# A change to a kernel

A Trainium2 kernel in raw Bass. Each change is traced through the code before it is run; then its result is given, and at the end why.

## The inputs

From the reference program:

~~~python
D_MODEL = 1024
BATCH = 1
SEQ = 256
DEPTH = 1
M_HEADS = 4
M_HEAD_DIM = 128
M_WIDTH = M_HEADS * M_HEAD_DIM
M_CONV = 4
M_CHUNK = 64
A_HEADS = 8
A_HEAD_DIM = 64
A_WIDTH = A_HEADS * A_HEAD_DIM
MOBA_BLOCK = 256
MOBA_TOPK = 3
Q_BLOCK = 64
ROPE_THETA = 10000.0
D_FF = ((8 * D_MODEL + 3 * 256 - 1) // (3 * 256)) * 256
N_MOD = 6
IN_SPLITS = (M_WIDTH, M_WIDTH, M_WIDTH, M_WIDTH, M_HEADS, M_HEADS, A_WIDTH, A_WIDTH, A_WIDTH, D_MODEL, D_MODEL)
D_IN = 4 * M_WIDTH + 2 * M_HEADS + 3 * A_WIDTH + 2 * D_MODEL
F_GATE_OFFSET = 4 * M_WIDTH + M_HEADS
RMS_EPS = 1e-6
POOL_WINDOWS = (2, 4, 8, 16)
N_POOL_GROUPS = len(POOL_WINDOWS)
POOL_GROUP_DIM = D_MODEL // 8
POOL_WIDTH = N_POOL_GROUPS * POOL_GROUP_DIM
SSD_WIDTH = D_MODEL
SSD_HEAD_DIM = 64
SSD_HEADS = SSD_WIDTH // SSD_HEAD_DIM
SSD_GROUPS = 2
HEADS_PER_GROUP = SSD_HEADS // SSD_GROUPS
SSD_STATE = 128
SSD_CONV = 4
SSD_CHUNK = 128
CONV_DIM = SSD_WIDTH + 2 * SSD_GROUPS * SSD_STATE
PEER_HEADS = 8
D_KEY = 256
def setup_inputs(seed=0):
    out = dict(first_inputs(seed))
    for name, value in second_inputs(seed + 1).items():
        if name != "x":
            out[name + "_2"] = value
    return out
def setup_inputs(seed=0):
    import zlib
    import numpy as np
    out = dict(_drawn_inputs(seed))
    spreads = {}
    factors = {'ada_b': 2.704,
     'norm1_g': 8.0,
     'norm2_g': 7.099,
     'conv_b': 64.0,
     'm_norm_g': 8.0,
     'norm_mix_2': 6.003,
     'norm_ffn_2': 22.064,
     'pool_b_2': 8.0,
     'pool_scale_2': 3.61,
     'conv_b_2': 21.836,
     'd_skip_2': 200.0,
     'ssd_norm_2': 36.118,
     'norm_final_2': 25.711}
    for name, (base, spread) in spreads.items():
        noise = np.random.default_rng([zlib.crc32(name.encode()), seed]).standard_normal(out[name].shape)
        drawn = base * np.exp(spread * noise) if base else spread * noise
        out[name] = jnp.asarray(drawn.astype(out[name].dtype))
    for name, factor in factors.items():
        out[name] = (out[name] * factor).astype(out[name].dtype)
    return out
~~~

## The kernel

This version passes the check below. Parts that the changes do not touch are left out, as marked.

~~~python
from contextlib import ExitStack, contextmanager
import concourse.bass as bass
from concourse import mybir
F32 = mybir.dt.float32
F32R = mybir.dt.float32r
F16 = mybir.dt.float16
I32 = mybir.dt.int32
U32 = mybir.dt.uint32
ALU = mybir.AluOpType
ACT = mybir.ActivationFunctionType
AX = mybir.AxisListType
P = 128
T = 256
NT = T // P
D = 1024
KC = D // P
MH, MD = 4, 128
# ... lines 18 to 51 left out
SLOTS = 4
HALF = 512
RING_A = (("tok_v", 4), ("gates", 1), ("mixers", 40), ("ssq2", 1), ("gate", 22),
          ("ssq_both", 1), ("win2_pool", 4), ("win2_z", 8), ("ssd_decay", 16), ("x_scale", 1), ("ssq_ssd", 1), ("ssq_ffn", 1), ("query", 16),
          ("experts", 128))
RING_D = (("ssq1", 1), ("tok_qk", 4), ("qk", 8), ("attn_scores", 8), ("m_decay", 4), ("gate_cols", 1), ("m_scores", 4),
          ("m_out", 4), ("ymT", 4), ("proj", 16), ("wout", 8), ("up", 22), ("down", 4), ("dt", 1), ("xbc", 12), ("dt_cols", 1),
          ("xs_tok", 4), ("pool", 4), ("cb", 2), ("ssd", 8), ("wout2", 4), ("scores", 16), ("picksT", 4))
BANKS = 4
# ... lines 61 to 70 left out
    at, n = {}, 0
    for name, count in stages:
        at[name] = n
        n += count
    return at
A_AT, D_AT = starts(RING_A), starts(RING_D)
# ... lines 77 to 92 left out
    before = {c: c.n for c in per}
# ... lines 94 to 102 left out
        self.eng, self.sem, self.count = eng, sem, Count()
# ... lines 104 to 107 left out
class Fill:
    def __init__(self, pe, psum, ready, drained):
        self.pe, self.psum, self.ready, self.drained, self.count = pe, psum, ready, drained, Count()
    def bank(self):
        n = self.count.n
        self.count.n += 1
        assert n >= BANKS or self.count.loop is None
        if n >= BANKS:
            self.pe.wait_ge(self.drained, self.count.value(BANKS))
        return self.psum[:, n % BANKS, :]
    def full(self, ins):
        ins.then_inc(self.ready, 1)
class Empty:
    def __init__(self, eng, psum, ready, drained):
        self.eng, self.psum, self.ready, self.drained, self.count = eng, psum, ready, drained, Count()
    def bank(self):
        n = self.count.n
        self.count.n += 1
        self.eng.wait_ge(self.ready, self.count.value())
        return self.psum[:, n % BANKS, :]
    def free(self, ins, settle=False):
# ... lines 129 to 131 left out
def two_mixers_program(nc, x, c, c_2, pos, cols_in, bias_tok, pool_w, keys, ada, ada2, gates, tok, feat, proj,
                       wout, gateup, down, dt, win2, wout2, query, expert_down, expert_up, out):
    with ExitStack() as ctx:
        def sb(name, shape, dt=F32):
            return ctx.enter_context(nc.sbuf_tensor(name, shape, dt))
        sems = {}
        def sem(name):
            if name not in sems:
                sems[name] = ctx.enter_context(nc.semaphore(name))
            return sems[name]
        psA = ctx.enter_context(nc.psum_tensor("psA", [P, BANKS, 512], F32))
# ... lines 143 to 146 left out
        def at_place(name, at, n, dt=F32):
            return nc.alloc_sbuf_tensor_at(name, [P, n], dt, offset=map_at + 4 * at)
        RAW, HI, LO, X_AT, M_AT, H_AT, ARENA = 0, 4096, 6144, 8192, 10240, 12288, 16384
        raw = at_place("raw", RAW, SLOTS * 1024)
        w_hi = at_place("w_hi", HI, SLOTS * HALF, F32R)
        w_lo = at_place("w_lo", LO, SLOTS * HALF, F32R)
        xT = at_place("xT", X_AT, KC * T)[:, :].rearrange("p (k t) -> p k t", t=T)
# ... lines 154 to 158 left out
        ident = sb("ident", [P, P])
        ones = sb("ones", [P, P])
# ... lines 161 to 163 left out
        mods = sb("mods", [P, 2, 48])
        scale_cols = sb("scale_cols", [P, 2, KC])
        eps = sb("eps", [P, 1])
# ... lines 167 to 236 left out
        after = ADA_SLOTS * D + 2 * D
        keysT = part(arena, after, 16, NK)
        z2T = part(arena, after + 2048, 24, T)
        at = after + 2048 + 24 * T
# ... lines 241 to 250 left out
        xn2 = part(arena, at, KC, T)
# ... lines 252 to 276 left out
        r_i, r_f, r_abs, r_e, r_u, r_t, r_l, r_s = [row(i) for i in range(8)]
        rows_1 = psA[:, (A_AT["ssq_both"] + 1) % BANKS, :]
        rows_2 = psA[:, (A_AT["ssq_both"] + 2) % BANKS, :]
# ... lines 280 to 282 left out
        mx = part(small, 16, 16)
        nmx = part(small, 32, 16)
        sums = part(small, 48, 16)
        rsums = part(small, 64, 16)
        m_stat = part(small, 80, 5, NT * MH)
# ... lines 288 to 293 stand in the diff
        one_root = part(small, 233, 1)
# ... lines 295 to 302 stand in the diff
        iota_k = rms[:, P:2 * P]
        top_v = part(late, 0, NT * QH, TOPK)
        pick_a = part(late, 256, NT * QH, TOPK)
        pick_b = part(late, 512, NT * QH, TOPK)
        idx = part(late, 768, NT * QH, 2, TOPK)
# ... lines 308 to 320 left out
        GROUPS = 2
# ... lines 322 to 332 left out
        raw_full = [sem(f"raw_full{s}") for s in range(SLOTS)]
        ada_full = [sem(f"ada_full{s}") for s in range(2 * KC)]
        raw_first_full = [sem(f"raw_first_full{s}") for s in range(SLOTS)]
        hi_ready, lo_ready, half_used, ada_used = sem("hi_ready"), sem("lo_ready"), sem("half_used"), sem("ada_used")
        a_ready, a_drained = sem("a_ready"), sem("a_drained")
        d_ready, d_drained = sem("d_ready"), sem("d_drained")
        block = ctx.enter_context(nc.Block())
        @block.sync
        def _(sp):
# ... lines 342 to 345 left out
            for z in range(2):
                sp.dma_start(xT[:, 4 * z:4 * z + 4, :], x[:, 4 * z:4 * z + 4, :]).then_inc(sem(f"x_in{z}"), 16)
            units, adas = Count(), Count()
            def load(src, width=1024):
                n = units.n
                units.n += 1
                if n >= 2 * SLOTS:
                    v = 2 * (n - (SLOTS if n >= 3 * SLOTS else 2 * SLOTS)) + 2
                    sp.wait_ge(lo_ready, v if units.loop is None else units.loop * 2 + v)
                own_place = SLOTS <= n < 2 * SLOTS
                dst = (raw_first if own_place else raw)[:, n % SLOTS * 1024:(n % SLOTS + 1) * 1024]
                if width < 1024:
                    dst = dst.rearrange("p (a n) -> p a n", n=width)
# ... lines 359 to 365 left out
            def stream(src, n, beside=None):
                turns, rest = divmod(n, 4)
# ... lines 368 to 439 left out
        def _(pool):
# ... lines 441 to 451 left out
            halves = Count()
# ... lines 453 to 461 left out
            def sum_heads():
# ... lines 463 to 465 left out
                nc.gpsimd.tensor_tensor(xn2[:, 0, :], xn2[:, 0, :], xn2[:, 1, :], ALU.add).then_inc(sem("y_sums"), 1)
            for first, n in ((0, DVE_FIRST), (DVE_LAST, MIX_FIRST + 2 - DVE_LAST),
# ... lines 468 to 471 left out
                elif first:
                    pool.wait_ge(lo_ready, halves.n)
# ... lines 474 to 482 left out
            for j in range(2):
                nc.gpsimd.tensor_tensor(mT[:, j, :], U[:, KC + j, :], rinv[:, :], ALU.mult).then_inc(sem("y_first_pair"), 1)
        @block.scalar
        def _(act):
            A = Empty(act, psA, a_ready, a_drained)
# ... lines 488 to 495 left out
            nc.scalar.copy(bias_hi[rows, :], bias_rows[rows, 0:512]).then_inc(sem("bias_hi"), 1)
            halves = Count()
            def next_stage():
                next_stage.n += 1
            next_stage.n = 0
            def split_half():
                n = halves.n
                halves.n += 1
                if n >= SLOTS:
                    act.wait_ge(half_used, halves.value(SLOTS) + next_stage.n)
                if 8 <= n < 16 and n % 2 == 0:
                    act.wait_ge(raw_first_full[n // 2 % SLOTS], 16)
                elif n % 2 == 0:
                    at = 16 * (n // 8 + (1 if n < 8 else 0))
                    act.wait_ge(raw_full[n // 2 % SLOTS], at if halves.loop is None else halves.loop * 2 + at)
                nc.scalar.copy(w_hi[:, n % SLOTS * HALF:(n % SLOTS + 1) * HALF], raw_half(n)).then_inc(hi_ready, 1)
            def split(n_units=1):
                for _ in range(2 * n_units):
                    split_half()
            def table_of_roots():
                nc.scalar.activation(one_root, eps[:, 0:1], ACT.Sqrt)
            def square(src, sq, j, n, ready, signal):
                act.wait_ge(*ready)
                nc.scalar.activation(sq[:, j:j + n, :], src[:, j:j + n, :], ACT.Square,
                                     scale=D ** -0.5).then_inc(sem(signal), 1)
# ... lines 521 to 531 stand in the diff
                    nc.scalar.activation(roots[:, 1, :], sums[:, 1, :], ACT.Sqrt,
# ... lines 533 to 542 stand in the diff
                    nc.scalar.activation(h_hi[:, j, :], sq[:, j, :], ACT.Identity, bias=shifts[:, j:j + 1],
                                         scale=1.0).then_inc(sem("h_hi"), 1)
                    if j == split_behind:
                        split_half()
            norm_modulated.n = 0
            act.wait_ge(sem("eps_set"), 1)
            for k in range(KC // 2):
                act.wait_ge(sem(f"x_in{k // 2}"), 16)
                nc.scalar.activation(xn[:, 2 * k:2 * k + 2, :], xT[:, 2 * k:2 * k + 2, :], ACT.Square,
# ... lines 552 to 557 left out
            act.wait_ge(d_ready, D_AT["ssq1"] + 1)
            nc.scalar.activation(rms[:, :], psD[:, D_AT["ssq1"] % BANKS, 0:T], ACT.Sqrt,
                                 bias=eps[:, 0:1]).then_inc(d_drained, 1)
            def first_h(j):
                act.wait_ge(ada_used, 2 * j + 2)
                nc.scalar.activation(scale_cols[:, 0, j:j + 1], mods[:, 0, KC + j:KC + j + 1], ACT.Identity,
                                     bias=scale_b[:, j:j + 1], scale=col("norm1", j))
                own(nc.scalar.activation(mods[:, 0, j:j + 1], mods[:, 0, j:j + 1], ACT.Identity,
                                         bias=col("ada_b", j), scale=1.0))
# ... lines 567 to 569 left out
                nc.scalar.copy(h_hi[:, j, :], xn[:, j, :]).then_inc(sem("h_hi"), 1)
# ... lines 571 to 584 left out
            def log1p_exp(k, between=None):
# ... lines 586 to 592 left out
                nc.scalar.activation(r_l[0:n, :], r_u[0:n, :], ACT.Ln).then_inc(sem("row_ln"), 1)
# ... lines 594 to 600 left out
            def qk_bias(j):
# ... lines 602 to 605 left out
                nc.scalar.activation(b[:, T:2 * T], b[:, 0:T], ACT.Identity,
                                     bias=col("b_feat", j)).then_inc(sem("qk_biased"), 1)
# ... lines 608 to 612 left out
            def m_silu(first):
                for j in range(first, first + 4):
                    act.wait_ge(d_drained, D_AT["qk"] + j + 1)
                    nc.scalar.activation(convT[:, j, :], convT[:, j, :], ACT.Silu,
                                         bias=col("conv_b", j)).then_inc(sem("m_qk"), 1)
# ... lines 618 to 653 left out
            for u in range(8, Z_N):
                split_half()
                A.free(nc.scalar.activation(zT[:, u, :], A.bank()[:, 0:T], ACT.Identity,
                                            bias=col("b_feat", u)))
# ... lines 658 to 674 left out
            def upper_m(j):
                act.wait_ge(d_drained, D_AT["proj"] + 2 * j + 2)
                nc.scalar.copy(h_hi[:, j, :], mT[:, j, :]).then_inc(sem("m_hi"), 1)
# ... lines 678 to 684 left out
            for j in range(KC):
                if j < KC - 1:
                    split(1)
                square(xT[:, :, :], xn, j, 1, (d_drained, D_AT["wout"] + j + 1), "x_squared")
            split(1)
            norm_modulated("ssq2", xn, mods[:, 0, 3 * KC:4 * KC])
            def f_upper(j):
                act.wait_ge(d_drained, j + (D_AT["up"] + 1))
                nc.scalar.copy(f_hi[:, j, :], fT[:, j, :]).then_inc(sem("f_hi"), 1)
# ... lines 694 to 700 left out
            with repeat(act, 5, {A.count: 4, halves: 16}) as i:
# ... lines 702 to 704 left out
            f_upper(FC - 1)
            for at, n, src in ((0, T, mask_st[:, :]), (T, P, mask_st[:, 0:P])):
                nc.scalar.copy(mask_r[:, at:at + n], src).then_inc(sem("decay_consts"), 1)
            nc.scalar.copy(ident_r, ident[:, :]).then_inc(sem("decay_consts"), 1)
            for at in (0, P, 2 * P):
                nc.scalar.copy(u_rows[:, at:at + P], mask_st[:, P:T]).then_inc(sem("decay_consts"), 1)
# ... lines 711 to 722 stand in the diff
            log1p_exp(1, split_half)
            def xbc_silu(j):
                act.wait_ge(d_drained, D_AT["xbc"] + j + 1)
                nc.scalar.activation(xbcT[:, j, :], xbcT[:, j, :], ACT.Silu,
                                     bias=col("conv_b2", j)).then_inc(sem("xbc"), 1)
            split_half()
            split(6)
# ... lines 730 to 732 left out
            for at, n in ((0, 0), (T, P)):
                nc.scalar.copy(u_rows[0:SH, at:at + T - n], r_u[0:SH, n:T]).then_inc(sem("u_upper"), 1)
# ... lines 735 to 738 left out
            def upper_mix(j):
                nc.scalar.copy(mix_hi[:, j, :], mixT[:, j, :]).then_inc(sem("mix_hi"), 1)
# ... lines 741 to 745 left out
            for j in range(KC):
                split(1)
                A.free(nc.scalar.activation(z2T[:, Z2_Z + j, :], A.bank()[:, 0:T], ACT.Silu))
                if j >= KC - NPOOL + 1:
                    act.wait_ge(d_drained, D_AT["pool"] + j - (KC - NPOOL))
                    upper_mix(j - (KC - NPOOL + 1))
            act.wait_ge(d_drained, D_AT["dt_cols"] + 1)
            for h in range(SH):
                if h >= 4:
                    act.wait_ge(d_ready, D_AT["ssd"] + (h - 4) // 2 + 1)
                b = A.bank()
                nc.scalar.activation(ssd_w[:, h % 4, 0:T], b[:, 0:T], ACT.Exp, bias=s_cols[:, 0, 0, h:h + 1])
                A.free(nc.scalar.activation(ssd_w[:, h % 4, T:3 * P], b[:, T:3 * P], ACT.Exp,
                                            bias=s_cols[:, 0, 1, h:h + 1]))
                if h == 3:
                    act.wait_ge(d_drained, D_AT["pool"] + NPOOL)
                    upper_mix(NPOOL - 1)
            next_stage()
            table_of_roots()
            squares(mixT[:, NPOOL:MIXC, :], xn2, lambda k: (d_drained, D_AT["ssd"] + 2 * k + 2), "y_squares")
            split(1)
            A.count.n += 1
            nc.scalar.activation(rms[:, :], A.bank()[:, 0:T], ACT.Sqrt, bias=eps[:, 0:1]).then_inc(sem("y_roots"), 1)
            split(1)
            for j in range(NPOOL, MIXC):
                act.wait_ge(sem("ssd_normed"), j - NPOOL + 1)
# ... lines 772 to 781 stand in the diff
                b = A.bank()
                if j >= 4:
                    act.wait_ge(d_ready, D_AT["scores"] + j - 4 + 1)
                A.free(nc.scalar.copy(xn2[:, j % 4, :], b[:, 0:T]))
            act.wait_ge(d_drained, D_AT["scores"] + 2 * QH)
            next_stage()
            def activate(dst):
                split(1)
                A.free(nc.scalar.activation(dst, A.bank()[:, 0:T], ACT.Gelu))
            with repeat(act, EARLY // 4, {A.count: 4, halves: 8}) as i:
# ... lines 792 to 811 left out
            for j in range(EARLY + 8, P - LATE):
# ... lines 813 to 815 left out
                if P - LATE - 6 <= j < P - LATE - 2:
                    if j == P - LATE - 6:
                        act.wait_ge(sem("picked"), 1)
                    for _ in range(2):
                        e = P - LATE + EARLY + 2 * ones_n.n
                        ones_n.n += 1
                        nc.scalar.copy(arena[:, e * T:(e + 2) * T],
                                       ones[:, :].unsqueeze(1).broadcast_to([P, 4, P])).then_inc(sem("last_ones"), 1)
# ... lines 824 to 832 left out
            def u_upper(j, slot):
                nc.scalar.copy(u_hi[:, slot, :], U[:, j, :]).then_inc(sem("u_hi"), 1)
# ... lines 835 to 864 left out
            for h in range(2):
                act.wait_ge(sem("y_banks"), 2 * h + 1)
                nc.scalar.copy(y_tok[:, 0, h * HALF:(h + 1) * HALF], psA[:, 2 * h, :]).then_inc(sem("y_first"), 1)
# ... lines 868 to 875 left out
            nc.scalar.activation(roots[:, 0, :], psA[:, 0, 0:2 * NT].rearrange("p (t c) -> p c t", c=2)[:, 0, :],
                                 ACT.Sqrt, bias=eps[:, 0:1]).then_inc(sem("final_roots"), 1)
            act.wait_ge(sem("final_rows"), 2)
            nc.scalar.copy(rinv[:, :], psA[:, 2, 0:T]).then_inc(sem("final_copied"), 1)
        @block.vector
        def _(dve):
            Dr = Empty(dve, psD, d_ready, d_drained)
# ... lines 883 to 885 left out
            V.memset(eps[:, :], EPS).then_inc(sem("eps_set"), 1)
# ... lines 887 to 890 left out
            def ada_block(which, j, c=None):
# ... lines 892 to 897 left out
                V.scalar_tensor_tensor(out=block, in0=block, scalar=1.0,
                                       in1=c_row[:, which, :] if c is None else c, op0=ALU.mult, op1=ALU.mult,
                                       accum_out=mods[:, which, bass.ds(j, 1)]).then_inc(ada_used, 1)
            lows = Count()
            def lower_half():
# ... lines 903 to 905 left out
                w = slice(n % SLOTS * HALF, (n % SLOTS + 1) * HALF)
                V.tensor_tensor(w_lo[:, w], raw[:, n % 8 * HALF:(n % 8 + 1) * HALF], w_hi[:, w].bitcast(F32),
                                ALU.subtract).then_inc(lo_ready, 1)
            def lower_weights(n_units=1):
                for _ in range(2 * n_units):
                    lower_half()
            def ada_bias(which, lo, hi, bias, blocks):
                dve.wait_ge(ada_used, blocks)
                own(V.tensor_tensor(mods[:, which, lo * KC:hi * KC], mods[:, which, lo * KC:hi * KC],
                                    col(bias, lo * KC, (hi - lo) * KC), ALU.add))
# ... lines 916 to 936 stand in the diff
                                           in1=inverse, op0=ALU.mult, op1=ALU.mult).then_inc(sem(signal), 1)
            def norm_modulated(name, xn_, gain, shift):
                inverse = inverse_root(name)
                for j in range(KC + 1):
                    if j < KC:
                        V.scalar_tensor_tensor(out=xn_[:, j, :], in0=xT[:, j, :], scalar=gain[:, j:j + 1],
                                               in1=inverse, op0=ALU.mult,
                                               op1=ALU.mult).then_inc(sem("xn_ready"), 1)
                    if j >= 1:
                        norm_modulated.n += 1
                        dve.wait_ge(sem("h_hi"), norm_modulated.n)
# ... lines 948 to 954 stand in the diff
                V.tensor_tensor(dst, src, upper.bitcast(F32), ALU.subtract).then_inc(sem(signal), 1)
            dve.wait_ge(sem("pos_in"), 16)
            own(V.tensor_copy(posf, pos_i[:, :]))
            for t in range(NT):
                own(V.tensor_scalar(trig[:, 2, t, :], col("inv_freq", 0, 32), posf[:, t:t + 1], None, ALU.mult))
# ... lines 960 to 976 left out
            V.tensor_copy(block_r[rows, :], ident[rows, 0:TOK_BLOCKS]).then_inc(sem("bias_lo"), 1)
# ... lines 978 to 986 left out
            def inverted(j):
                V.tensor_tensor(xn[:, j, :], xT[:, j, :], rinv[:, :], ALU.mult).then_inc(sem("x_inverted"), 1)
# ... lines 989 to 992 left out
            for j in range(KC):
# ... lines 994 to 997 left out
                if j == 0:
                    dve.wait_ge(d_drained, D_AT["ssq1"] + 1)
# ... lines 1000 to 1007 left out
            for b in range(2):
                for t in range(NT):
                    bank = Dr.bank()
                    turned = bank.rearrange("p (g d) -> p g d", d=32)
                    dst = toks[:, t, b * 512:(b + 1) * 512]
# ... lines 1013 to 1046 left out
            def conv_pair(j, dst, weights, at, biased=None):
                w = COLS[weights][0]
                banks = []
# ... lines 1050 to 1054 left out
                for back in range(CONV):
                    for k in range(2):
                        tap = cols[:, w + (j + k) * CONV + CONV - 1 - back:w + (j + k) * CONV + CONV - back]
                        if back == 0:
                            ins = V.tensor_scalar(dst[:, j + k, :], banks[k], tap, None, ALU.mult)
                        else:
                            dve.wait_ge(own.sem, own.count.value(1 if back < CONV - 1 else 1 - k))
                            ins = V.scalar_tensor_tensor(out=dst[:, j + k, back:T], in0=banks[k][:, 0:T - back],
# ... lines 1063 to 1117 left out
            for h in range(MH):
                b = Dr.bank()[:, 0:2 * (MD + 1)].rearrange("p (t d) -> p t d", t=NT)
                own(V.tensor_copy(nd[:, 2 * h:2 * h + 2, :], b))
                for t in range(NT):
                    ins = V.tensor_tensor_reduce(xn[:, 0, t * MD:(t + 1) * MD], b[:, t, 0:MD], nd[:, 2 * h + t, 0:MD],
# ... lines 1123 to 1146 left out
            for j in range(MH):
                dve.wait_ge(a_drained, MIXER_BANKS["attn", j] + 1)
# ... lines 1149 to 1154 left out
            dve.wait_ge(d_drained, D_AT["ymT"] + MH)
# ... lines 1156 to 1172 left out
            lower_m(KC - 2)
            lower_m(KC - 1)
            ada_bias(0, 2, 3, "ada_b", 24)
            def residual(j, bank, gate_col):
                return V.scalar_tensor_tensor(out=xT[:, j, :], in0=bank, scalar=gate_col[:, j:j + 1],
                                              in1=xT[:, j, :], op0=ALU.mult, op1=ALU.add)
# ... lines 1179 to 1185 stand in the diff
                V.tensor_tensor(xn[:, 0, :], xn[:, 0, :], xn[:, j, :], ALU.add).then_inc(sem("x_added"), 1)
                dve.wait_ge(sem("x_added"), j)
            for j in range(KC):
                if j == 6:
                    ada_bias(0, 3, 5, "ada_b", 40)
                    gains(0, 1, 4, "norm2")
                Dr.free(residual(j, Dr.bank()[:, 0:T], mods[:, 0, 2 * KC:3 * KC]), settle=True)
# ... lines 1193 to 1196 left out
                if j == KC - 2:
                    lows.n = 2 * DVE_FIRST
                    dve.wait_ge(lo_ready, lows.n)
# ... lines 1200 to 1205 left out
            V.tensor_scalar(both[:, 1, :], both[:, 1, :], EPS, None, ALU.add).then_inc(sem("both_w"), 1)
# ... lines 1207 to 1209 left out
            def up_chunk(j, behind=True):
                b = Dr.bank()
                dve.wait_ge(a_drained, j + (A_AT["gate"] + 1))
# ... lines 1213 to 1225 left out
            V.tensor_tensor(picks_r, ident[:, 0:SH], ident[:, LOW_ROWS:LOW_ROWS + SH],
# ... lines 1227 to 1230 left out
                lower_weights()
            ada_bias(0, 5, 6, "ada_b", 78)
            ada_bias(1, 0, 5, "ada_b2", 88)
            gains(1, 0, 1, "norm_mix")
            own(V.tensor_tensor(scale_cols[:, 0, :], scale_cols[:, 0, :], col("normf", 0, KC), ALU.mult))
            gains(1, 1, 4, "norm_ffn")
# ... lines 1237 to 1243 stand in the diff
                    settle=True)
            def pool_consts():
                own(V.memset(inv_t[:, 0, :], 1.0))
                own(V.tensor_tensor_scan(inv_t[:, 1, :], inv_t[:, 0, :], inv_t[:, 0, :], 0.0, ALU.add, ALU.max))
                own(V.memset(pool_a[:, :, 0:16], 0.0))
                own(V.memset(pool_b[:, :, 0:16], 0.0))
                own(V.reciprocal(inv_t[:, 0, :], inv_t[:, 1, :]))
# ... lines 1251 to 1278 left out
            def pool_sums(g):
                if g == 0:
                    dve.wait_ge(a_drained, A_AT["win2_pool"] + NPOOL)
# ... lines 1282 to 1324 left out
            inverse = inverse_root("ssq_ssd")
# ... lines 1326 to 1402 left out
            def one_hots(t):
# ... lines 1404 to 1407 left out
                first, second = hot[:, n % GROUPS, 0, :, :], hot[:, n % GROUPS, 1, :, :]
# ... lines 1409 to 1473 left out
            for h in range(2):
                dve.wait_ge(sem("y_banks"), 2 * h + 2)
                V.tensor_copy(y_tok[:, 1, h * HALF:(h + 1) * HALF], psA[:, 2 * h + 1, :]).then_inc(sem("y_second"), 1)
                for k in range(2 * h, 2 * h + 2):
                    dve.wait_ge(sem("y_turned"), k + 1)
                    for z in range(2):
                        residual(2 * k + z, psD[:, k, z * T:(z + 1) * T],
                                 mods[:, 1, 5 * KC:6 * KC]).then_inc(sem("x_final"), 1)
            dve.wait_ge(sem("final_roots"), 1)
            V.reciprocal(inverses[:, 0, :], roots[:, 0, :]).then_inc(sem("final_inverse"), 1)
            dve.wait_ge(sem("final_rows"), 1)
            dve.wait_ge(sem("x_final"), KC)
            for j in range(2, KC):
                V.scalar_tensor_tensor(out=mT[:, j, :], in0=xT[:, j, :], scalar=col("norm_final", j),
                                       in1=psA[:, 1, 0:T], op0=ALU.mult, op1=ALU.mult).then_inc(sem("y_ready"), 1)
        @block.tensor
        def _(pe):
            A = Fill(pe, psA, a_ready, a_drained)
            Dr = Fill(pe, psD, d_ready, d_drained)
            mm = nc.tensor.matmul
            halves = Count()
            norms = Count()
            def half():
                n = halves.n
                halves.n += 1
                pe.wait_ge(lo_ready, halves.value())
                s = slice(n % SLOTS * HALF, (n % SLOTS + 1) * HALF)
                return w_hi[:, s], w_lo[:, s]
            def begun(ins):
                if halves.n > 1:
                    ins.then_inc(half_used, 1)
            def stage_ends():
                pe.drain().then_inc(half_used, 1)
            def product(o, w, m, start, stop, opens=False):
                first = mm(o, w[0], m[0], start=start, stop=False, skip_group_check=True)
                if opens:
# ... lines 1510 to 1540 stand in the diff
                        pe.wait_ge(*ready(first + k))
                    done = product(b[:, 0:T], [part_[:, k * P:(k + 1) * P] for part_ in w],
                                   [part_[:, first + k, :] for part_ in rhs],
                                   start=first + k == 0, stop=last and k == 3, opens=k == 0)
                return done
            def unit(R, rhs, ready=None, beside=None):
                b = R.bank()
                for h in range(2):
                    done = half_blocks(b, half(), rhs, 4 * h, h == 1, ready)
                    if h == 1:
                        R.full(done)
                    if beside:
                        beside(h)
            def keep_clock(bank, n):
                for _ in range(n):
                    mm(bank[:, T:T + P], ones[:, :], ident[:, :], start=True, stop=True)
            def two_units(R0, R1, banks, rhs, ready):
                n = halves.n
                halves.n += 4
                def product_of(u, j):
                    h = n + 2 * u + j // 4
                    s = h % SLOTS * HALF + j % 4 * P
                    if j % 4 == 0:
                        pe.wait_ge(lo_ready, h + 1)
# ... lines 1565 to 1568 left out
                    second = mm(o, w[0], m[1], start=False, stop=False, skip_group_check=True)
                    third = mm(o, w[1], m[0], start=False, stop=j == KC - 1, skip_group_check=True)
                    return first, second, third
                for j in range(KC):
                    pe.wait_ge(*ready(j))
                    first, _, third = product_of(0, j)
                    if j % 4 == 0:
                        first.then_inc(half_used, 1)
                    if j == KC - 1:
                        R0.full(third)
                    first, second, third = product_of(1, j)
                    if j == KC - 1:
                        first.then_inc(half_used, 1)
                        second.then_inc(half_used, 1)
                        R1.full(third)
            def columns(R, n, rhs, second=None, ends=True, ready=None):
                per = 4 if second is None else 8
                turns, rest = divmod(n, per)
# ... lines 1587 to 1601 left out
            def row_unit(banks, rhs, first, last, R, between=None):
                for h in range(2):
                    w = half()
                    for k in range(4):
                        n = 4 * h + k
                        if first and n % 2 == 0:
                            banks.append(R.bank())
                        done = product(banks[n // 2][:, (n % 2) * T:(n % 2 + 1) * T],
                                       [part_[:, k * P:(k + 1) * P] for part_ in w], rhs,
                                       start=first and n % 2 == 0, stop=last, opens=k == 0)
                        if last and n % 2 == 1:
# ... lines 1613 to 1618 stand in the diff
                    pe.wait_ge(*ready(k))
# ... lines 1620 to 1632 stand in the diff
            def tok_bank(R, block):
                b = R.bank()
                rows = slice(0, TOK_BLOCKS)
                for part_ in (bias_hi, bias_lo):
                    mm(b, block_r[rows, block:block + 1].broadcast_to([TOK_BLOCKS, P]), part_[rows, :],
                       start=part_ is bias_hi, stop=False, skip_group_check=True)
                return b
            pe.wait_ge(sem("c_one"), 1)
            for k in range(2):
                mm(c_banks[:, k * 512:(k + 1) * 512], ones[0:1, :], c_one[:, k * 512:(k + 1) * 512],
# ... lines 1643 to 1645 left out
            banks = [[tok_bank(A, 2) for _ in range(NT)]]
            pe.wait_ge(sem("x_sums"), 1)
            Dr.full(mm(ssq_bank[:, 0:T], ones[:, :], xn[:, 0, :], start=True, stop=True))
            banks = [[tok_bank(Dr, 0) for _ in range(NT)], [tok_bank(Dr, 1) for _ in range(NT)]] + banks
# ... lines 1650 to 1675 left out
            def turn_qk(j):
                pe.wait_ge(d_drained, D_AT["tok_qk"] + 2 * NT)
# ... lines 1678 to 1683 left out
            def attn_scores(h):
                pe.wait_ge(a_drained, MIXER_BANKS["qkT", 2 * (h // 2) + 1] + 1)
# ... lines 1686 to 1706 left out
            def attn_out(pr):
                b = A.bank()
                for z in range(2):
                    h = 2 * pr + z
                    pe.wait_ge(a_drained, MIXER_BANKS["probsT", h] + 1)
# ... lines 1712 to 1717 left out
            def m_out(h):
                pe.wait_ge(d_drained, D_AT["m_scores"] + h + 1)
                pe.wait_ge(a_drained, A_AT["tok_v"] + 2 * NT)
# ... lines 1721 to 1747 left out
            with repeat(pe, 2, {halves: 8, Dr.count: 8}):
                for _ in range(8):
                    b = Dr.bank()
                    y = [part_[:, _ % 2 * 4:_ % 2 * 4 + 4, :] for part_ in (y_hi, y_lo)]
                    ready = (lambda k: (sem("y_lo"), 4 + k + 1)) if _ == 0 else None
                    Dr.full(half_blocks(b, half(), y, 0, True, ready))
            stage_ends()
            columns(Dr, 8, h_parts, ready=lambda k: (sem("m_lo"), k + 1))
            b = A.bank()
            first_banks = [A.bank(), Dr.bank()]
            keep_clock(first_banks[1], 2)
            pe.wait_ge(sem("x_added"), KC - 2)
            mm(b[:, 0:T], ones[:, :], xn[:, 0, :], start=True, stop=False)
            pe.wait_ge(sem("x_squared"), KC)
            A.full(mm(b[:, 0:T], ones[:, :], xn[:, KC - 1, :], start=False, stop=True))
            keep_clock(first_banks[0], 18)
            two_units(A, Dr, first_banks, h_parts, lambda k: (sem("h_lo"), KC + k + 1))
            columns(A, 42, h_parts, Dr)
# ... lines 1766 to 1773 stand in the diff
                pe.wait_ge(sem("dt_rows"), 1)
                b = Dr.bank()
                for k, src in ((0, r_u), (1, r_i)):
                    for t in range(NT):
                        at = (k * NT + t) * SH
                        last = nc.tensor.transpose(b[:, at:at + SH], src[0:SH, t * P:(t + 1) * P],
                                                   ident[0:SH, 0:SH])
                Dr.full(last)
            def turn_xs(j):
                t, side = divmod(j, 2)
# ... lines 1784 to 1801 left out
            behind = {0: (dt_cols,), 1: (turn_xs, 0), 2: (turn_xs, 1), 3: (turn_xs, 2), 4: (turn_xs, 3),
# ... lines 1803 to 1815 left out
            def ssd_pair(j):
                pe.wait_ge(sem("ssd_w"), j + 1)
                b = Dr.bank()
                for z in range(2):
# ... lines 1820 to 1822 left out
                    mm(o[:, 0:T], xs_tok[:, 0, h * SP:(h + 1) * SP], w[:, 0:T], start=True, stop=False,
                       skip_group_check=True)
                    last = mm(o[:, P:T], xs_tok[:, 1, h * SP:(h + 1) * SP], w[:, T:3 * P], start=False, stop=True,
                              skip_group_check=True)
                Dr.full(last)
# ... lines 1828 to 1832 left out
                cb(g)
            for h in range(2, 4):
                ssd_decay(h)
            for j in range(KC):
                if j < KC - 2:
# ... lines 1838 to 1851 stand in the diff
                b = Dr.bank()
                for t in range(NT):
# ... lines 1854 to 1861 stand in the diff
                    unit(A, h_parts)
                if j == 2 * QH - 1:
                    stage_ends()
                if j >= 1:
                    key_scores(j - 1)
# ... lines 1867 to 1869 left out
            for src in [picked[:, z, :] for z in range(3)] + [low_over_high]:
                b = Dr.bank()
                for t in range(NT):
                    last = nc.tensor.transpose(b[:, t * P:(t + 1) * P], src[:, t * P:(t + 1) * P], ident[:, :])
# ... lines 1874 to 1902 left out
            def expert(j, n, first=False):
                pe.wait_ge(sem("u_lo"), n)
                u = (u_hi[:, j % 4, :], u_lo[:, j % 4, :])
                for h in range(2):
                    w = half()
                    for t in range(NT):
                        if first:
                            late_unit = P - BANKS + (2 * h + t - A_AT["experts"] - P) % BANKS
                            pe.wait_ge(a_drained, A_AT["experts"] + late_unit + 1)
# ... lines 1912 to 1959 left out
def kernel(**inputs):
# ... lines 1961 to 1972 left out
        for src, to in at:
# ... lines 1974 to 1984 left out
    down = a["expert_down_2"][0].reshape(P, P, KC, P)
    down = np.ascontiguousarray(down.transpose(1, 3, 2, 0)).reshape(P, P, D)
# ... lines 1987 to 2002 left out
    for name, (at, width) in COLS.items():
# ... lines 2004 to 2036 left out
~~~

## The check

Each version is built for the chip and then run in the instruction-level simulator with its race detector on. The run must end, and the outputs must be finite and agree with the reference within bounds. A version can fail by a data race, a semaphore race, a deadlock, NaN or inf, wrong values, a read of memory that it has not written, or a refusal by the build. The simulator fills memory that was never written with NaN and refuses most reads of bytes that still belong to an earlier tile.

## Change 1, to the kernel above

~~~diff
--- before.py
+++ after.py
@@ -288,6 +288,7 @@
         s_cols = part(small, 128, 2, NT, SH)
         a_col = part(small, 192, 2)
         both_w = part(small, 208, KC, 2)
+        sum_rows = r_l[0:2, :]
         roots = part(small, 224, 2, NT)
         inverses = part(small, 228, 2, NT)
         eps_both = part(small, 232, 1)
@@ -295,8 +296,6 @@
         posf = part(small, 200, 2)
         rinv = sb("rinv", [P, T])
         rms = sb("rms", [P, T])
-        inv_diag = rms[:, :].rearrange("p (t n) -> p t n", t=NT)
-        x_diag = rinv[:, :].rearrange("p (t n) -> p t n", t=NT)
         pos_i = sb("pos_i", [P, NT], I32)
         scores = part(arena, 28672, NT, 2 * QH, NK)
         eq = part(arena, 28672, TOPK, NT * QH, TOPK)
@@ -521,11 +520,23 @@
             def squares(src, sq, ready, signal="sq_ready"):
                 for k in range(KC // 2):
                     square(src, sq, 2 * k, 2, ready(k), signal)
+            def residual_squares(last_bank, n):
+                for k in range(KC // 2 - 1):
+                    square(xT[:, :, :], xn2, 2 * k, 2, (d_drained, last_bank - 2 + k), "sq_ready")
+                square(xT[:, :, :], xn2, KC - 2, 1, (sem("x_seventh"), n), "sq_ready")
+                square(xT[:, :, :], xn2, KC - 1, 1, (d_drained, last_bank + 1), "sq_ready")
+            def copy_sums(name, n):
+                act.wait_ge(sem("row_sums"), n)
+                nc.scalar.copy(sum_rows, psA[0:2, A_AT[name] % BANKS, 0:T]).then_inc(sem("sums_copied"), 1)
             def roots_of(name):
-                if name == "ssq_both":
+                if name in ("ssq_both", "ssq_ffn"):
                     A.count.n += 1
                     act.wait_ge(a_ready, A_AT[name] + 1)
                     b = psA[:, A_AT[name] % BANKS, :]
+                if name == "ssq_ffn":
+                    nc.scalar.activation(roots[:, 0, :], b[:, 0:2 * NT].rearrange("p (t c) -> p c t", c=2)[:, 0, :],
+                                         ACT.Sqrt, bias=eps[:, 0:1]).then_inc(sem("roots"), 1)
+                elif name == "ssq_both":
                     sums = b[:, 0:2 * NT].rearrange("p (t c) -> p c t", c=2)
                     nc.scalar.activation(roots[:, 0, :], sums[:, 0, :], ACT.Sqrt,
                                          bias=eps[:, 0:1]).then_inc(sem("x_roots"), 1)
@@ -533,10 +544,10 @@
                                          bias=eps_both).then_inc(sem("roots"), 1)
                 else:
                     A.free(nc.scalar.activation(rms[:, :], A.bank()[:, 0:T], ACT.Sqrt, bias=eps[:, 0:1]))
-            def norm_modulated(name, sq, shifts, ready=None, split_behind=None):
-                if ready:
-                    squares(xT[:, :, :], sq, ready)
+            def norm_modulated(name, sq, shifts, behind=None, split_behind=None):
                 roots_of(name)
+                if behind:
+                    behind()
                 for j in range(KC):
                     norm_modulated.n += 1
                     act.wait_ge(sem("xn_ready"), norm_modulated.n)
@@ -711,12 +722,12 @@
             next_stage()
             with repeat(act, 5, {halves: 8}):
                 split(4)
-            split(1)
+            split_half()
             table_of_roots()
-            squares(xT[:, :, :], xn2, lambda k: (d_drained, D_AT["down"] + k + 1))
-            split(1)
-            next_stage()
-            norm_modulated("ssq_both", xn2, mods[:, 1, 0:KC], split_behind=6)
+            residual_squares(D_AT["down"] + 3, 1)
+            copy_sums("ssq_both", 1)
+            split_half()
+            norm_modulated("ssq_both", xn2, mods[:, 1, 0:KC], lambda: (split(1), next_stage()), split_behind=6)
             split_half()
             split(1)
             nc.scalar.activation(a_col[0:SH, 0:1], col("a_log", parts=SH), ACT.Exp).then_inc(sem("a_exp"), 1)
@@ -772,10 +783,12 @@
                 upper_mix(j)
                 if j in (5, 7, 9):
                     split(1)
-            split(6)
-            squares(xT[:, :, :], xn2, lambda k: (d_drained, D_AT["wout2"] + k + 1))
-            split(1)
-            norm_modulated("ssq_ffn", xn2, mods[:, 1, 3 * KC:4 * KC])
+            split(5)
+            split_half()
+            residual_squares(D_AT["wout2"] + 3, 2)
+            copy_sums("ssq_ffn", 2)
+            split_half()
+            norm_modulated("ssq_ffn", xn2, mods[:, 1, 3 * KC:4 * KC], lambda: split(1))
             next_stage()
             for j in range(2 * QH):
                 split(1)
@@ -916,21 +929,17 @@
             def gains(which, k, vec, name):
                 own(V.scalar_tensor_tensor(out=scale_cols[:, k, :], in0=mods[:, which, vec * KC:(vec + 1) * KC],
                                            scalar=1.0, in1=col(name, 0, KC), op0=ALU.add, op1=ALU.mult))
-            def diagonal(dst, root_cols, inverse_cols, signal):
-                own(V.reciprocal(inverse_cols, root_cols))
-                for t in range(NT):
-                    V.tensor_scalar(dst[:, t, :], ident[:, :], inverse_cols[:, t:t + 1], None,
-                                    ALU.mult).then_inc(sem(signal), 1)
             def inverse_root(name):
-                if name != "ssq_both":
-                    inverse = rinv[:, :] if name != "ssq_ssd" else psA[:, A_AT[name] % BANKS, T:2 * T]
-                    dve.wait_ge(*((sem("y_roots"), 1) if name == "ssq_ssd" else (a_drained, A_AT[name] + 1)))
-                    own(V.reciprocal(inverse, rms[:, :]))
-                    return inverse
-                dve.wait_ge(sem("roots"), 1)
-                diagonal(inv_diag, roots[:, 1, :], inverses[:, 1, :], "inv_diag")
-                dve.wait_ge(sem("inv_rows"), 1)
-                return psA[:, A_AT[name] % BANKS, T:2 * T]
+                if name in ("ssq_both", "ssq_ffn"):
+                    c, n = (1, 1) if name == "ssq_both" else (0, 2)
+                    dve.wait_ge(sem("roots"), n)
+                    V.reciprocal(inverses[:, c, :], roots[:, c, :]).then_inc(sem("inverted"), 1)
+                    dve.wait_ge(sem("inv_rows"), n)
+                    return psA[:, A_AT[name] % BANKS, T:2 * T]
+                inverse = rinv[:, :] if name != "ssq_ssd" else psA[:, A_AT[name] % BANKS, T:2 * T]
+                dve.wait_ge(*((sem("y_roots"), 1) if name == "ssq_ssd" else (a_drained, A_AT[name] + 1)))
+                own(V.reciprocal(inverse, rms[:, :]))
+                return inverse
             def scaled(dst, src, gain, inverse, signal):
                 for j in range(KC):
                     V.scalar_tensor_tensor(out=dst[:, j, :], in0=src[:, j, :], scalar=gain[:, j:j + 1],
@@ -948,7 +957,7 @@
                         V.scalar_tensor_tensor(out=h_lo[:, j - 1, :], in0=xn_[:, j - 1, :],
                                                scalar=shift[:, j - 1:j], in1=h_hi[:, j - 1, :].bitcast(F32),
                                                op0=ALU.add, op1=ALU.subtract).then_inc(sem("h_lo"), 1)
-                if name == "ssq_both":
+                if name in ("ssq_both", "ssq_ffn"):
                     dve.sem_inc(a_drained, 1)
             norm_modulated.n = 0
             def lower(dst, src, upper, signal):
@@ -1179,7 +1188,9 @@
             def residual_all(gate_col):
                 for k in range(BANKS):
                     b = Dr.bank()
-                    residual(2 * k, b[:, 0:T], gate_col)
+                    ins = residual(2 * k, b[:, 0:T], gate_col)
+                    if k == BANKS - 1:
+                        ins.then_inc(sem("x_seventh"), 1)
                     Dr.free(residual(2 * k + 1, b[:, T:2 * T], gate_col), settle=True)
             def add_square(j):
                 dve.wait_ge(sem("x_squared"), j + 1)
@@ -1237,7 +1248,7 @@
             residual_all(mods[:, 0, 5 * KC:6 * KC])
             norm_modulated("ssq_both", xn2, scale_cols[:, 0, :], mods[:, 1, 0:KC])
             dve.wait_ge(sem("x_roots"), 1)
-            diagonal(x_diag, roots[:, 0, :], inverses[:, 0, :], "x_diag")
+            V.reciprocal(inverses[:, 0, :], roots[:, 0, :]).then_inc(sem("x_inverse"), 1)
             S = slice(0, SH)
             own(V.memset(r_s[S, :], 0.0))
             Dr.free(V.tensor_scalar(r_f[S, :], Dr.bank()[S, 0:T], col("dt_bias", parts=SH), None, ALU.add),
@@ -1510,31 +1521,25 @@
                     begun(first)
                 mm(o, w[0], m[1], start=False, stop=False, skip_group_check=True)
                 return mm(o, w[1], m[0], start=False, stop=stop, skip_group_check=True)
-            def inverse_rows(o, diag, signal, n):
+            def inverse_rows(o, c):
                 for t in range(NT):
-                    pe.wait_ge(sem(signal), n + t + 1)
-                    last = mm(o[:, t * P:(t + 1) * P], ones[:, :], diag[:, t, :], start=True, stop=True)
+                    last = mm(o[:, t * P:(t + 1) * P], inverses[:, c, t:t + 1].broadcast_to([P, P]), ident[:, :],
+                              start=True, stop=True)
                 return last
-            def ssq(src):
-                b = A.bank()
+            def ssq_columns(b, src, weights, n):
                 for j in range(KC):
-                    if j % 2 == 0:
+                    if j % 2 == 0 or j == KC - 1:
                         norms.n += 1
                         pe.wait_ge(sem("sq_ready"), norms.n)
-                    last = mm(b[:, 0:T], ones[:, :], src[:, j, :], start=j == 0, stop=j == KC - 1)
+                    last = mm(b[0:2, 0:T], weights(j), src[:, j, :], start=j == 0, stop=j == KC - 1)
+                last.then_inc(sem("row_sums"), 1)
+                pe.wait_ge(sem("sums_copied"), n)
+                for t in range(NT):
+                    last = nc.tensor.transpose(b[:, 2 * t:2 * t + 2], sum_rows[:, t * P:(t + 1) * P], ident[0:2, 0:2])
                 A.full(last)
-            def ssq_both(src, weights, between):
-                b = A.bank()
-                for j in range(KC):
-                    if j % 2 == 0:
-                        norms.n += 1
-                        pe.wait_ge(sem("sq_ready"), norms.n)
-                    for t in range(NT):
-                        last = mm(b[:, 2 * t:2 * t + 2], src[:, j, t * P:(t + 1) * P], weights[:, j, :],
-                                  start=j == 0 and t == 0, stop=j == KC - 1, skip_group_check=True)
-                A.full(last)
-                between()
-                inverse_rows(b[:, T:2 * T], inv_diag, "inv_diag", 0).then_inc(sem("inv_rows"), 1)
+            def inverse_spread(b, c, n):
+                pe.wait_ge(sem("inverted"), n)
+                inverse_rows(b[:, T:2 * T], c).then_inc(sem("inv_rows"), 1)
             def half_blocks(b, w, rhs, first, last, ready=None):
                 for k in range(4):
                     if ready is not None:
@@ -1613,6 +1618,28 @@
                             R.full(done)
                     if between and h == 1:
                         between()
+            def last_rows(banks, rhs, at):
+                n = halves.n
+                halves.n += 4
+                for j in range(KC):
+                    for u in range(2):
+                        h = n + 2 * u + j // 4
+                        s = h % SLOTS * HALF + j % 4 * P
+                        if j % 4 == 0:
+                            pe.wait_ge(lo_ready, h + 1)
+                        w = [part_[:, s:s + P] for part_ in (w_hi, w_lo)]
+                        m = [part_[:, at + u, :] for part_ in rhs]
+                        o = banks[j // 2][:, (j % 2) * T:(j % 2 + 1) * T]
+                        first = mm(o, w[0], m[0], start=False, stop=False, skip_group_check=True)
+                        second = mm(o, w[0], m[1], start=False, stop=False, skip_group_check=True)
+                        third = mm(o, w[1], m[0], start=False, stop=u == 1, skip_group_check=True)
+                        if u == 0 and j % 4 == 0:
+                            first.then_inc(half_used, 1)
+                        if u == 1 and j == KC - 1:
+                            first.then_inc(half_used, 1)
+                            second.then_inc(half_used, 1)
+                    if j % 2 == 1:
+                        Dr.full(third)
             def row_blocks(n, rhs, ready, in_second=None):
                 banks = []
                 def one(k, first=False, last=False, between=None):
@@ -1620,13 +1647,14 @@
                     row_unit(banks, [part_[:, k, :] for part_ in rhs], first, last, Dr, between)
                 one(0, first=True)
                 one(1, between=in_second)
-                turns, rest = divmod(n - 3, 4)
+                turns, rest = divmod(n - 4, 4)
                 with repeat(pe, turns, {halves: 8}) as i:
                     for j in range(4):
                         one(i * 4 + (j + 2))
                 for j in range(rest):
                     one(turns * 4 + 2 + j)
-                one(n - 1, last=True)
+                pe.wait_ge(*ready(n - 1))
+                last_rows(banks, rhs, n - 2)
                 stage_ends()
             pe.wait_ge(sem("consts"), 1)
             h_parts = (h_hi, h_lo)
@@ -1766,8 +1794,11 @@
             row_blocks(FC, (f_hi, f_lo), lambda k: (sem("f_lo"), k + 1))
             pe.wait_ge(sem("both_w"), 1)
             first_banks = [Dr.bank(), Dr.bank()]
-            ssq_both(xn2, both_w, lambda: keep_clock(first_banks[0], 5))
-            keep_clock(first_banks[0], 7)
+            b = A.bank()
+            ssq_columns(b, xn2, lambda j: both_w[:, j, :], 1)
+            keep_clock(first_banks[0], 3)
+            inverse_spread(b, 1, 1)
+            keep_clock(first_banks[0], 6)
             two_units(Dr, Dr, first_banks, h_parts, lambda k: (sem("h_lo"), 2 * KC + k + 1))
             columns(Dr, XBC - 1, h_parts, ends=False)
             def dt_cols():
@@ -1838,14 +1869,20 @@
                     ssd_decay(2 * j + 4)
                     ssd_decay(2 * j + 5)
                 elif j == KC - 1:
-                    A.full(inverse_rows(A.bank(), x_diag, "x_diag", 0))
+                    pe.wait_ge(sem("x_inverse"), 1)
+                    A.full(inverse_rows(A.bank(), 0))
                 ssd_pair(j)
             def ssq_heads():
                 b = A.bank()
                 pe.wait_ge(sem("y_sums"), 1)
                 A.full(mm(b[:, 0:T], ones[:, :], xn2[:, 0, :], start=True, stop=True))
             row_blocks(MIXC, (mix_hi, mix_lo), lambda k: (sem("mix_lo"), k + 1), ssq_heads)
-            ssq(xn2)
+            b = A.bank()
+            first_banks = [A.bank(), A.bank()]
+            ssq_columns(b, xn2, lambda j: ones[:, 0:2], 2)
+            keep_clock(first_banks[0], 3)
+            inverse_spread(b, 0, 2)
+            keep_clock(first_banks[0], 6)
             pe.wait_ge(sem("keys_in"), 16)
             def key_scores(j):
                 pe.wait_ge(a_drained, A_AT["query"] + j + 1)
@@ -1854,8 +1891,6 @@
                     last = mm(b[:, t * NK:(t + 1) * NK], xn2[:, j % 4, t * P:(t + 1) * P], keysT[:, j, :],
                               start=True, stop=True)
                 Dr.full(last)
-            first_banks = [A.bank(), A.bank()]
-            keep_clock(first_banks[0], 16)
             two_units(A, A, first_banks, h_parts, lambda k: (sem("h_lo"), 3 * KC + k + 1))
             for j in range(1, 2 * QH):
                 if j >= 2:
~~~

### Trace

**Step 1. Inventory, in the diff's order.**
- `sum_rows = r_l[0:2, :]` is a new SBUF alias. `inv_diag` and `x_diag` (on `rms`, `rinv`) go.
- ACT: `residual_squares` makes five `sq_ready` increments and waits on `x_seventh`. `copy_sums` waits on `row_sums`, reads PSUM rows 0:2 and signals `sums_copied`. `roots_of("ssq_ffn")` no longer frees its bank.
- ACT: `norm_modulated` takes `behind`; splits are redistributed around both norms.
- DVE: `diagonal` is replaced by `reciprocal` with `inverted`/`x_inverse`. `ssq_ffn` now reads its inverse from PSUM, and `dve.sem_inc(a_drained, 1)` also covers it.
- DVE: `residual_all` signals `x_seventh`.
- PE: `inverse_rows` by broadcast stationary, `ssq_columns`, `inverse_spread`, `last_rows`; `row_blocks` uses `n - 4`. Call sites are changed, and the `ssq_ffn` and two query banks are taken before the sums.

**Step 2. Do the square counts agree?** ACT gives k=0,1,2 plus two single columns: 5. PE waits at j=0,2,4,6,7: 5. `norms` therefore reaches 5, then 10. The drained waits are `last_bank - 2 + k` = `D_AT["down"]+1+k`, and finally +4, which match banks 0..3. Column 6 is read after `x_seventh`, raised by `residual(2 * k)` at k=3. Values 1 and 2 fit two calls of `residual_all`.

**Step 3. The sums.** `mm(b[0:2, 0:T], weights(j), src[:, j, :])` has stationary [128,2] and moving [128,256], so it yields [2,256]. ACT copies it after `row_sums`. PE writes the same bank again only after `sums_copied`. Each transpose turns [2,128] into [128,2] at columns 0:2 and 2:4, the same layout as the old `b[:, 2 * t:2 * t + 2]`. For ffn, `ones[:, 0:2]` gives two equal columns and c=0 is read. Values hold.

**Step 4. Is `sum_rows` free?** `log1p_exp` writes `r_l` on ACT. The first norm's transposes precede the `a_ready` that ACT awaits before reaching `log1p_exp(1)`. The storage behind `row(i)` is left out, so an overlay at the ffn stage cannot be decided.

**Step 5. The inverse.** The stationary operand has [k,m] = inv[k] and the moving operand is the identity, so out[m,n] = inv[n], as required. `tok_bank` already uses a broadcast stationary. PE waits `inverted`, which follows `roots`, which follows ACT's PSUM reads; `x_roots` comes before `roots` on ACT's FIFO. No bank conflict arises. `x_inverse` is awaited at j == KC-1, and the later overwrite of `inverses[:, 0, :]` comes after the x_scale bank was consumed.

**Step 6. `last_rows`.** With n=22, units are 0, 1, 2..17 (four turns), 18, 19, then 20 and 21. With n=12, they are 0, 1, 2..9, then 10 and 11. Halves are E-4..E-1, one per slot. j picks half `j // 4`, block `j % 4`, as `row_unit` does. `half_used` gets E-4 at j=0, E-3 at j=4, then E-2 and E-1 at j=7, and the drain gives E. At each count that many halves are finished, since matmuls complete in program order. Last half E-1 sits in the slot of E-5 and needs count E-4, given at j=0 before the j=4 wait. No cycle.

**Step 7. ACT's splits.** Ffn: 10+1+1+2 = 14 halves, against 12+2 before. Both: 1+1+2 = 4 before `next_stage`, against 2+2. Half E is now the last one before the squares; it needs E-4 used, signalled at j=4. The halves wanted by `last_rows` are all split earlier. This closes.

**Step 8. PSUM banks of psA.** The starts sum to ssq_both 68, x_scale 97, ssq_ssd 98, ssq_ffn 99, query 100. PE takes 99, 100, 101 with waits 96, 97, 98, all met by frees that precede the norm. `keep_clock` writes bank 0, while DVE reads bank 3. Bank 3 is reused by query 3 (n=103). DVE's reads are complete before its `sem_inc`, because `h_hi` for j=7 depends on `xn_ready` for j=7. No data is damaged there.

**Step 9. Who increments `a_drained`, and is the order fixed?** Formerly ACT freed bank 99 and then the query banks, all from one engine. Now DVE frees 99 with a standalone `dve.sem_inc(a_drained, 1)` after its last `h_lo` instruction. That instruction raises `h_lo` itself, through `.then_inc(sem("h_lo"), 1)`. The chain continues: `h_lo` 3·KC+8, PE's `two_units`, `R0.full`, ACT's `A.free` of query 0, also on `a_drained`. Nothing in it passes through the `sem_inc`, which comes later in DVE's program.

With 99 earlier increments, PE next waits in `key_scores(0)` for `A_AT["query"] + 1` = 101. It can be met by DVE's increment plus query 0, or by query 0 plus query 1 while DVE's is outstanding, if ACT can free query 1 before PE passes this wait. Query 3's bank wait, 100, comes after that wait in PE's program.

**Step 10. Does another wait close it?** ACT before query 0 does `split(1)`, waiting on `half_used` (PE) and `raw_full` (loads). PE's `two_units` waits on `lo_ready` for four halves. If DVE lowered those halves after the norm, the order would be fixed, but those lines are left out; the printed Pool loop suggests Pool does it. The first norm had such a link: after ssq_both both products go to `Dr`, and XBC banks need DVE frees placed after its `sem_inc` before any win2_pool bank is freed. The ffn norm goes straight to `two_units(A, A, ...)` and lacks it. The Trainium skill's PSUM page separates sequencer-only semaphore operations from engine instructions, so completion of the `h_lo` instruction says nothing about the later `sem_inc`.

**Step 11. Weighing.** Arithmetic, half counts, banks and deadlock checks hold. The one printed opening is `a_drained`: increments 99 and 100 come from DVE and ACT with no ordering edge, and PE waits on 101. The data would probably still be right. A checker of semaphore order would be expected to report it, if the hidden lowering lines give no edge. The forecast is a semaphore race, with considerable room for a pass.

Verdict before the run: it fails with a semaphore race (chance of passing: 46 in 100).

### Result

The version passed the check.

## Why change 1 passed

A near version deadlocked:

~~~text
DeadlockException: Deadlock detected!
simulate(): machine quiescent with 7 timeline(s) still parked — deadlock:
  Core 0: DVE waits for an instruction of its own.
  The program has branches, so an instruction said to be still to come may never run.
  Core 0: DVE is stuck at I-4486 (EventSemaphore, just before kernel.py:1252): xn_ready (Sem183) is 16 and must be >= 24. DVE I-4785 (TensorScalarPtr, kernel.py:951) would add 1, but comes 173 instructions after this wait, on the same engine; 7 more instructions would add to it.
[cut]
~~~

From that version to this one:

~~~diff
--- before.py
+++ after.py
@@ -959,5 +959,4 @@
                                                op0=ALU.add, op1=ALU.subtract).then_inc(sem("h_lo"), 1)
                 if name in ("ssq_both", "ssq_ffn"):
-                    dve.wait_ge(sem("xn_ready"), norm_modulated.n)
                     dve.sem_inc(a_drained, 1)
             norm_modulated.n = 0
~~~

The place most easily broken is the release of the PSUM bank that holds the inverse. The DVE reads `psA[:, A_AT[name] % BANKS, T:2 * T]` eight times, then frees the bank with a bare `dve.sem_inc(a_drained, 1)`. The PSUM page says a sequencer instruction does not wait for earlier engine instructions to complete, so program order alone is no proof.

`dve.wait_ge(sem("h_hi"), norm_modulated.n)` supplies it. In the last trip the DVE waits for the eighth `h_hi`. ACT raises that only after waiting for the eighth `xn_ready`, which the last reader of the bank raises. The `h_lo` instruction still in flight reads SBUF. All reads of the bank are therefore complete before the increment.

The near version added `dve.wait_ge(sem("xn_ready"), norm_modulated.n)`, a second wait for the same fact with the wrong count. The DVE's counter follows `h_hi`, which `first_h` has already raised eight times without raising `xn_ready`; PE's `2 * KC + k + 1` for `h_lo` shows the same offset. After `ssq_both` the counter is 24 and `xn_ready` is 16, as the message prints. The next eight increments come later on the same engine. Without that line the cycle is gone and the `h_hi` wait still orders the release.

On a chip. No chip run of this version is shown, and a pass in the simulator leaves that open.

The trace in hindsight. Step 11 went wrong in its forecast. Step 9 stated that the wait for 101 "can be met by DVE's increment plus query 0, or by query 0 plus query 1", and step 11 treated that as the likely failure, but before ACT frees query 1 its `split(1)` waits for a `half_used` that PE raises only in query 2's unit, after `key_scores(0)`. Step 11 assumed that increments from two engines without a printed edge become a reported race. The run reported none. Whether an edge exists in the lowering order or the checker accepts this case is not shown by any message.

The printed lines did allow one more check. ACT frees query banks in order, so 101 implies query 0 is free. A count of 100 reached through query 0 implies `h_lo` had reached 32, hence that every read of bank 3 was complete. Each way of meeting those waits is harmless to the data.

Step 8 had already shown that the reads of the bank are complete before the `sem_inc`, and step 11 did not carry that through to the waits of step 9. Step 8's bank numbers and the count of 99 earlier increments recount correctly. The increments from DVE and ACT with no ordering edge are present in the passing version.

To carry over. When a bank is freed by a bare semaphore increment, find the wait that proves its last reader complete, and check any added wait against the count of its own semaphore. If increments of two engines can meet a wait, test which combinations the other waits allow before forecasting a failure.
